# A change to a kernel

A Trainium2 kernel in Tile. Each change is traced through the code before it is run; then its result is given, and at the end why.

## The inputs

From the reference program:

~~~python
D_MODEL = 1024
BATCH = 1
SEQ = 2048
DEPTH = 1
HEAD_DIM = 64
N_SLOTS = 8
GROUP_PATTERNS = ((128, 1), (512, 4), (2048, 16))
N_ATTN_GROUPS = len(GROUP_PATTERNS)
ATTN_WIDTH = N_SLOTS * HEAD_DIM
QKV_WIDTH = N_ATTN_GROUPS * ATTN_WIDTH
BLOCK = 128
SSM_WIDTH = 512
SSM_GROUP = 16
SSM_GROUPS = SSM_WIDTH // SSM_GROUP
SSM_STATE = 64
DT_MIN = 1e-3
DT_MAX = 1e-1
N_BRANCHES = 2
D_IN = 3 * QKV_WIDTH + ATTN_WIDTH + 2 * SSM_WIDTH + N_BRANCHES * D_MODEL
DEEPNORM_ALPHA = (2.0 * DEPTH) ** 0.25
DEEPNORM_BETA = (8.0 * DEPTH) ** -0.25
LN_EPS = 1e-5
kernel_name = "hybrid_dilated_attn_s5_gated_deepnorm"
_drawn_inputs = setup_inputs
def setup_inputs(seed: int = 0) -> dict:
    key = jax.random.key(seed)
    ks = jax.random.split(key, 20)
    f32 = jnp.float32
    def nrm(k, shape, scale):
        return jax.random.normal(k, shape, f32) * scale
    x = jax.random.normal(ks[0], (BATCH, SEQ, D_MODEL), f32)
    w_in = nrm(ks[1], (DEPTH, D_MODEL, D_IN), D_MODEL ** -0.5)
    w_in = w_in.at[:, :, 2 * QKV_WIDTH:3 * QKV_WIDTH].multiply(DEEPNORM_BETA)
    lam_re = -0.5 + nrm(ks[2], (DEPTH, SSM_GROUPS, SSM_STATE), 0.01)
    lam_im = (math.pi * jnp.arange(SSM_STATE, dtype=f32))[None, None, :] + nrm(ks[3], (DEPTH, SSM_GROUPS, SSM_STATE), 0.01)
    log_dt = jax.random.uniform(ks[4], (DEPTH, SSM_GROUPS), f32, math.log(DT_MIN), math.log(DT_MAX))
    b_re = nrm(ks[5], (DEPTH, SSM_GROUPS, SSM_STATE, SSM_GROUP), (2.0 * SSM_GROUP) ** -0.5)
    b_im = nrm(ks[6], (DEPTH, SSM_GROUPS, SSM_STATE, SSM_GROUP), (2.0 * SSM_GROUP) ** -0.5)
    c_re = nrm(ks[7], (DEPTH, SSM_GROUPS, SSM_GROUP, SSM_STATE), (2.0 * SSM_STATE) ** -0.5)
    c_im = nrm(ks[8], (DEPTH, SSM_GROUPS, SSM_GROUP, SSM_STATE), (2.0 * SSM_STATE) ** -0.5)
    d_skip = nrm(ks[9], (DEPTH, SSM_WIDTH), 1.0)
    w_glu = nrm(ks[10], (DEPTH, SSM_WIDTH, SSM_WIDTH), SSM_WIDTH ** -0.5)
    b_glu = nrm(ks[11], (DEPTH, SSM_WIDTH), 0.01)
    w_attn_up = nrm(ks[12], (DEPTH, ATTN_WIDTH, D_MODEL), ATTN_WIDTH ** -0.5)
    w_ssm_up = nrm(ks[13], (DEPTH, SSM_WIDTH, D_MODEL), SSM_WIDTH ** -0.5)
    w_o = nrm(ks[14], (DEPTH, D_MODEL, D_MODEL), DEEPNORM_BETA * D_MODEL ** -0.5)
    ln_g = 1.0 + nrm(ks[15], (DEPTH, D_MODEL), 0.01)
    ln_b = nrm(ks[16], (DEPTH, D_MODEL), 0.01)
    return {"x": x, "w_in": w_in, "lam_re": lam_re, "lam_im": lam_im, "log_dt": log_dt,
            "b_re": b_re, "b_im": b_im, "c_re": c_re, "c_im": c_im, "d_skip": d_skip,
            "w_glu": w_glu, "b_glu": b_glu, "w_attn_up": w_attn_up, "w_ssm_up": w_ssm_up,
            "w_o": w_o, "ln_g": ln_g, "ln_b": ln_b}
def setup_inputs(seed=0):
    import zlib
    import numpy as np
    out = dict(_drawn_inputs(seed))
    spreads = {}
    factors = {'lam_re': 64.0,
     'lam_im': 64.0,
     'log_dt': 64.0,
     'b_re': 64.0,
     'b_im': 64.0,
     'c_re': 64.0,
     'c_im': 64.0,
     'w_glu': 3.421,
     'b_glu': 200.0,
     'ln_g': 187.772,
     'ln_b': 187.404}
    for name, (base, spread) in spreads.items():
        noise = np.random.default_rng([zlib.crc32(name.encode()), seed]).standard_normal(out[name].shape)
        drawn = base * np.exp(spread * noise) if base else spread * noise
        out[name] = __import__('jax').numpy.asarray(drawn.astype(out[name].dtype))
    for name, factor in factors.items():
        out[name] = (out[name] * factor).astype(out[name].dtype)
    return out
~~~

## The kernel

This version passes the check below. Parts that the changes do not touch are left out, as marked.

~~~python
import math
from contextlib import ExitStack
import numpy as np
import concourse.bass as bass
import concourse.tile as tile
from concourse import mybir
from concourse._compat import with_exitstack
F32 = mybir.dt.float32
F32R = mybir.dt.float32r
I32 = mybir.dt.int32
AF = mybir.ActivationFunctionType
OP = mybir.AluOpType
PSUM = bass.MemoryType.PSUM
DRAM = bass.MemoryType.DRAM
SEQ, DM = 2048, 1024
HALF = 1024
NPAIR = 4
# ... lines 18 to 23 left out
def f32_parts(value, bits, count):
    parts, rest = [], value
    for _ in range(count - 1):
        m, e = math.frexp(rest)
        p = math.ldexp(round(math.ldexp(m, bits)), e - bits)
        parts.append(p)
        rest -= p
    parts.append(rest)
    return parts
@with_exitstack
def layer_kernel(ctx, tc, xT, xnat, w_in, w_v, w_up, w_glu, w_o, bglu, lng, lnb,
                 lam_re, lam_im, log_dt, bc_ri, dskip, ident_c, tabs_c, out):
    nc = tc.nc
    V, A, P, T, S = nc.vector, nc.scalar, nc.gpsimd, nc.tensor, nc.sync
    consts = ctx.enter_context(tc.tile_pool(name="consts", bufs=1))
    xpool = ctx.enter_context(tc.tile_pool(name="xpool", bufs=1))
    dram = ctx.enter_context(tc.tile_pool(name="dram", bufs=1, space=DRAM))
    psum = ctx.enter_context(tc.tile_pool(name="psum", bufs=1, space=PSUM))
    wp = ctx.enter_context(tc.tile_pool(name="wp", bufs=1))
    ctx.enter_context(tc.manual_schedule())
    ident = consts.tile([128, 128], F32, name="ident")
    tabs = consts.tile([128, 2, 256], F32, name="tabs")
    bgl = consts.tile([128, 4], F32, name="bgl")
    def load_consts():
        S.dma_start(ident, ident_c)
        S.dma_start(tabs, tabs_c)
        S.dma_start(bgl, bglu)
    def ps_tile(tag, bufs=1):
        return psum.tile([128, 512], F32, name=tag, tag=tag, bufs=bufs)
# ... lines 53 to 61 left out
    ncar = (1, 4, 8)
    carD = [[dram.tile([ncar[g], 128, 4, 128], F32, name=f"carD{p}{g}") for g in range(3)]
# ... lines 64 to 67 left out
        X["l", kt] = xpool.tile([128, HALF], F32R, name=f"xl{kt}", tag=f"x{8 + kt}")
        return X["h", kt], X["l", kt]
    def split_x(kt, raw, parts=1):
        hi, lo = x_tiles(kt)
        for k in range(parts):
            c = slice(k * HALF // parts, (k + 1) * HALF // parts)
            A.copy(hi[:, c], raw[:, c])
            V.tensor_tensor(lo[:, c], raw[:, c], hi[:, c].bitcast(F32), op=OP.subtract)
# ... lines 76 to 82 stand in the diff
        load(0)
        yield
        load(1)
        yield
        for kt in range(8):
            split_x(kt, raws[kt], 1 if kt else 2)
            if kt == 4:
                load_consts()
# ... lines 91 to 93 left out
    def next_x(h, last, raws):
        for kt, w in enumerate(last):
            yield 0.15 * w
            if kt:
                split_x(kt - 1, raws[kt - 1])
        split_x(7, raws[7])
    class Weights:
        def __init__(self, plan):
            self.plan, self.raws, self.splits, self.i = plan, [], [], 0
            self.open = False
        def fetch(self, upto):
            while len(self.raws) < min(upto, len(self.plan)):
                src = self.plan[len(self.raws)]
                n = src.shape[1]
                raw = wp.tile([128, HALF], F32, name="wraw", tag="wraw", bufs=2)
                if len(self.raws) > 1:
                    A.dma_start(raw[:, :n], src)
                else:
                    for c in range(0, n, 512):
                        S.dma_start(raw[:, c:c + 512], src[:, c:c + 512])
                self.raws.append((raw, n))
        def split(self, upto):
            upto = min(upto, len(self.plan))
            self.fetch(upto)
            while len(self.splits) < upto:
                self.begin()
                self.finish()
        def begin(self):
            raw, n = self.raws[len(self.splits)]
            left = len(self.plan) - len(self.splits)
            if left <= 4:
                hi, lo = (mpbox["mp"].tile([128, HALF], F32R, name=f"w{n_}", tag=f"m{2 * left - 1 - k_}")
                          for k_, n_ in enumerate(("hi", "lo")))
            else:
                hi = wp.tile([128, HALF], F32R, name="whi", tag="whi", bufs=2)
                lo = wp.tile([128, HALF], F32R, name="wlo", tag="wlo", bufs=2)
            self.splits.append((hi, lo))
            self.part(0)
        def part(self, k):
            hi, lo = self.splits[-1]
            raw, n = self.raws[len(self.splits) - 1]
            c = slice(k * n // 2, (k + 1) * n // 2)
            A.copy(hi[:, c], raw[:, c])
            P.tensor_tensor(lo[:, c], raw[:, c], hi[:, c].bitcast(F32), op=OP.subtract)
            self.open = k == 0
        def finish(self):
            if self.open:
                self.part(1)
        def take(self):
            self.split(self.i + 1)
            self.finish()
            self.i += 1
            return self.splits[self.i - 1]
        def ahead(self):
            if len(self.splits) <= self.i < len(self.plan):
                self.fetch(self.i + 1)
                self.begin()
        def ahead2(self):
            self.finish()
            self.fetch(self.i + 2)
    def gemm(wts, nkt, mh, ml, evac, outer=False, w=None, k0=0, banks=None):
        hi, lo = w or wts.take()
        last = 3 * nkt - 1
        lead = k0 == 0
        def mms(ps, t, kt):
            cols = slice(t * 512, (t + 1) * 512)
            wc = slice((k0 + kt) * 128, (k0 + kt + 1) * 128)
            for n, (w, m) in enumerate(((hi, mh), (hi, ml), (lo, mh))):
                T.matmul(ps, w[:, wc], m(kt)[:, cols], start=kt == 0 and n == 0, stop=3 * kt + n == last)
        if outer:
            ps = [ps_tile(*(banks[t] if banks else ("proj", 2))) for t in range(2)]
            for kt in range(nkt):
                for t in range(2):
                    mms(ps[t], t, kt)
                if kt == 1:
                    wts.ahead()
                if kt == min(5, nkt - 1):
                    wts.ahead2()
# ... lines 172 to 175 left out
        for t in range(2):
            ps = ps_tile("proj", 2)
            for kt in range(nkt):
                mms(ps, t, kt)
                if kt % 2 == 1:
                    if t == 0 and kt == 1 and lead:
                        wts.ahead()
                    if t == 0 and kt == min(5, nkt - 1) and lead:
                        wts.ahead2()
# ... lines 185 to 188 left out
    def xgemm(wts, evac, outer=False):
        banks = (("oa", 1), ("ob", 1)) if outer == "last" else None
        return gemm(wts, 8, lambda k: X["h", k], lambda k: X["l", k], evac, outer, banks=banks)
# ... lines 192 to 211 left out
    def first_blocks(load, evac):
        wts.fetch(1)
        next(load)
        next(load)
        wts.fetch(2)
        wts.begin()
        next(load)
        wts.finish()
        next(load)
        w = [wts.take(), wts.take()]
        ps = [[ps_tile(*b) for b in (("proj", 2), ("proj", 2))], [ps_tile(*b) for b in (("oa", 1), ("ob", 1))]]
        def mms(blk, kt):
            wc = slice(kt * 128, (kt + 1) * 128)
            for t in range(2):
                cols = slice(t * 512, (t + 1) * 512)
                for n, (a, m) in enumerate(((0, "h"), (0, "l"), (1, "h"))):
                    T.matmul(ps[blk][t], w[blk][a][:, wc], X[m, kt][:, cols],
                             start=kt == 0 and n == 0, stop=kt == 7 and n == 2)
        order = [(k, b) for k in range(6) for b in range(2)] + [(6, 0), (7, 0), (6, 1), (7, 1)]
        for kt, blk in order:
# ... lines 232 to 234 left out
            if (kt, blk) == (2, 1):
                wts.fetch(4)
            yield 6 * 0.216
            if (kt, blk) == (7, 0):
                wts.ahead()
                wts.finish()
# ... lines 241 to 244 left out
    def spread(bulk, load, every):
        for n, w in enumerate(bulk):
# ... lines 247 to 255 left out
    def pview(ap, g):
        return ap.rearrange("c (m b) -> c m b", b=(1, 4, 8)[g])
    def gview(ap, g):
        return ap.rearrange("c (b m) -> c m b", b=(1, 4, 8)[g])
    class Job:
        pass
    def job_proj(ap, wts, h, pair, g):
        j = Job()
        j.h, j.pair, j.g = h, pair, g
# ... lines 265 to 279 stand in the diff
            V.tensor_tensor(j.VA[:, sl, 64:128], src[:, :, 0:64], j.VA[:, sl, 0:64].bitcast(F32), op=OP.subtract)
            V.tensor_tensor(j.VB[:, sl, 0:64], src[:, :, 64:128], j.VB[:, sl, 64:128].bitcast(F32), op=OP.subtract)
        def ev_q(t, ps):
            a, b = ps[0:64], ps[64:128]
            A.copy(gdst(j.QA[0:64], g, t), pview(a, g))
            A.copy(gdst(j.QB[64:128], g, t), pview(b, g))
            V.tensor_tensor(gdst(j.QL[0:64], g, t), pview(a, g),
                            gdst(j.QA[0:64].bitcast(F32), g, t), op=OP.subtract)
            V.tensor_tensor(gdst(j.QL[64:128], g, t), pview(b, g),
                            gdst(j.QB[64:128].bitcast(F32), g, t), op=OP.subtract)
            if t == 1:
                A.dma_start(j.QA[64:128].bitcast(F32), j.QA[0:64].bitcast(F32))
# ... lines 292 to 297 stand in the diff
                            gdst(j.KA[0:64].bitcast(F32), g, t), op=OP.subtract)
            V.tensor_tensor(gdst(j.KB[0:64], g, t), pview(b, g),
                            gdst(j.KB[64:128].bitcast(F32), g, t), op=OP.subtract)
        def ev_v(b, ps):
            sl = slice(2 * b, 2 * b + 2)
            split_v(ps, sl)
            A.copy(vt[:, sl], ps[:, :, 128:256])
# ... lines 305 to 310 stand in the diff
        else:
            yield from v_gemm(g, ev_v)
        jobs.append(j)
    def token_tile(ap, g, i):
        n = (1, 4, 8)[g]
        w = 8 // n
        return ap.rearrange("c (m b) -> c b m", b=n)[:, i // w, 128 * (i % w):128 * (i % w) + 128]
    def v_gemm(g, evac):
        w = [wts.take(), None]
        for grp in range(2):
            ps = [ps_tile("proj", 2).rearrange("t (i c) -> t i c", i=2) for _ in range(2)]
            for half_k in range(2):
                if grp == 0 and half_k == 1:
                    w[1] = wts.take()
                for t in range(4):
                    o = ps[t // 2][:, t % 2]
                    for k4 in range(4):
                        kt = 4 * half_k + k4
                        wc = slice(k4 * 256, (k4 + 1) * 256)
                        for n, (m, wx) in enumerate((("h", 0), ("l", 0), ("h", 1))):
                            T.matmul(o, token_tile(X[m, kt], g, 4 * grp + t), w[half_k][wx][:, wc],
                                     start=kt == 0 and n == 0 and t % 2 == 0, stop=kt == 7 and n == 2,
                                     skip_group_check=True)
# ... lines 334 to 339 stand in the diff
                        evac(2 * grp + t // 2, ps[t // 2])
                    yield 6 * 0.216
# ... lines 342 to 347 stand in the diff
        cst = ap.tile([128, 6, 16], F32, name="cst")
        S.dma_start(cst, bass.AP(tensor=statD[h][pair].tensor, offset=statD[h][pair].offset,
                                 ap=[[16, 128], [2 * HALF, 6], [1, 16]]))
        yield
        nm = cst.rearrange("q (g s) c -> q g s c", g=3)
        M = ap.tile([128, 16], F32, name="cM")
        e = ap.tile([128, 3, 16], F32, name="ce")
        d = ap.tile([128, 3, 16], F32, name="cd")
        V.tensor_tensor(M, nm[:, 0, 0], nm[:, 1, 0], op=OP.min)
        V.tensor_tensor(M, M, nm[:, 2, 0], op=OP.min)
        V.tensor_tensor(e, M[:, None, :].to_broadcast([128, 3, 16]), nm[:, :, 0, :], op=OP.subtract)
        A.activation(e, e, AF.Exp)
        V.tensor_tensor(d, e, nm[:, :, 1, :], op=OP.mult)
# ... lines 361 to 365 left out
        S.dma_start(bass.AP(tensor=coefD[h][pair].tensor, offset=coefD[h][pair].offset,
# ... lines 367 to 369 left out
        o = [og[pair, g] for g in range(3)]
        cB = {}
        def load_coef(g):
            if last:
                cB[g] = ap.tile([128, HALF], F32, name="cB" + "012"[g], tag=("QA", "QB", "QL")[g], bufs=2)
            else:
                cB[g] = ap.tile([128, HALF], F32, name="cB")
            for s in range(2):
                S.dma_start(cB[g][64 * s:64 * s + 64],
                            bass.AP(tensor=coefD[h][pair].tensor,
                                    offset=coefD[h][pair].offset + (2 * g + s) * HALF,
                                    ap=[[0, 64], [1, HALF]]))
        last = h == 1 and pair == NPAIR - 1
        load_coef(0)
        yield
        if last:
# ... lines 386 to 401 stand in the diff
    fins = []
    self_done = object()
    def step_fin():
        for f in list(fins):
            if next(f, self_done) is self_done:
                fins.remove(f)
    def job_attn(ap, j):
        h, pair, g = j.h, j.pair, j.g
        r = DIL[g]
        bias = ap.tile([128, 2, 256], F32, name="bias")
        for s in range(2):
            slope = 2.0 ** (-(2 * pair + s + 1))
            V.tensor_scalar(bias[:, s], tabs[:, 1 if g == 2 else 0], -8.0 * slope * r, None, op0=OP.mult)
        VA, VB = j.VA, j.VB
        def save_car():
            keep = {0: slice(7, 8), 1: slice(1, 8, 2), 2: slice(0, 8)}[g]
            cd = carD[pair][g].rearrange("t k f c -> k t f c")
            S.dma_start(cd[:, :, 0], j.KA.bitcast(F32).rearrange("k (t c) -> k t c", c=128)[:, keep])
            S.dma_start(cd[:, :, 1], j.KB.bitcast(F32).rearrange("k (t c) -> k t c", c=128)[:, keep])
            S.dma_start(cd[:, :, 2], VA[:, keep].bitcast(F32))
            S.dma_start(cd[:, :, 3], VB[:, keep].bitcast(F32))
        prev = {}
        car_idx = {}
        for i in range(8):
            if g == 0:
                prev[i] = "tile" if i else ("car" if h else None)
                car_idx[i] = 0
            elif g == 1:
                prev[i] = "tile" if i % 2 else ("car" if h else None)
                car_idx[i] = i // 2
            else:
# ... lines 433 to 453 stand in the diff
            ps2 = [ps_tile("sca"), ps_tile("scb")]
            qc = slice(i * 128, (i + 1) * 128)
            for s in range(2):
                rows = slice(64 * s, 64 * s + 64)
                def mm(c0, n, k):
                    T.matmul(ps2[s][:, c0:c0 + n], QQ[s][:, qc], k, start=True, stop=False)
                    T.matmul(ps2[s][:, c0:c0 + n], j.QL[rows, qc], k[rows], start=False, stop=True)
# ... lines 461 to 467 stand in the diff
            sx = ap.tile([128, 2, 256], F32, name="Sx", bufs=2)
            Sx[i] = sx
            c = scol(i)
            for s in range(2):
                V.tensor_tensor_reduce(sx[:, s, lo:], ps2[s][:, lo:256], bias[:, s, lo:],
                                       scale=-0.125, scalar=3.0e38, op0=OP.add, op1=OP.min,
                                       accum_out=st[:, 0, s, c:c + 1])
            for s in range(2):
# ... lines 476 to 538 stand in the diff
            yield 0.5
            if step == 2 and h == 0:
# ... lines 541 to 547 stand in the diff
            ps = ps_tile("tr", 2)
            T.transpose(ps[0:32, 0:128], st.rearrange("q a s i -> q (a s i)"), ident)
            st = ap.tile([32, 128], F32, name="sr")
            V.tensor_copy(st, ps[0:32, 0:128])
        fins.append(save_stats(statD[h][pair][g], st, g))
        if g == 2:
            fins.append(fin(ap, h, pair))
        yield 0.2
    def save_stats(dst, st, g):
        yield
# ... lines 558 to 570 stand in the diff
            u3 = ut.rearrange("c (p n) -> c p n", p=16)
            A.copy(u3, ps.rearrange("c (n p) -> c p n", p=16))
            n0 = 64 * h + 32 * t
            A.dma_start(uD[b * 128:(b + 1) * 128, :, n0:n0 + 32], u3)
        return ev
    def u_block(h, b, outer=False):
        return xgemm(wts, u_evac(h, b), outer)
    def za_block(ap, pair):
        def ev(t, ps):
            if t == 0:
                zsil[pair] = ap.tile([128, HALF], F32, name="zs", bufs=1)
            zt = wp.tile([128, 512], F32, name="th", tag="th", bufs=2)
            A.activation(zt, ps, AF.Tanh, scale=0.5)
            V.scalar_tensor_tensor(zsil[pair][:, t * 512:(t + 1) * 512], zt, 1.0, ps, op0=OP.add, op1=OP.mult)
        return xgemm(wts, ev)
    def zs_block(h, b, outer=False):
# ... lines 587 to 595 left out
        yield from xgemm(wts, ev, outer)
        store(1)
    def gate_block(h, d, outer=False, early=False):
        box = {}
        def ev(t, ps):
            cols = slice(t * 512, (t + 1) * 512)
            if early:
                zt = wp.tile([128, 512], F32, name="th", tag="th", bufs=2)
                A.activation(zt, ps, AF.Tanh, scale=0.5)
                A.dma_start(gD[h][d][:, cols], zt)
# ... lines 606 to 608 left out
            A.activation(box["g"][:, cols], ps, AF.Tanh, scale=0.5)
            if t == 1:
                A.dma_start(gD[h][d], box["g"])
        return xgemm(wts, ev, outer)
    plan = []
    for h in range(2):
        plan += [w_in[40 + b] for b in range(4)]
        for pair in range(NPAIR):
            for g in range(3):
                plan += [w_in[12 * m + g * 4 + pair] for m in range(2)]
                if pair % 2 == 0:
                    plan += [w_v[pair // 2, g, k] for k in range(2)]
                else:
                    plan.append((w_in[36 + pair - 1], w_in[44 + pair // 2], w_in[36 + pair])[g])
# ... lines 623 to 627 left out
    plan += gate + gate + (glu + up + fin_o) * 2
    wts = Weights(plan)
    def drain(g):
        for _ in g:
            pass
    BLK = 48 * 0.216
    G = 32
    def s5_tables(sp):
# ... lines 636 to 643 stand in the diff
            used[i] += n
            return arena[i][:, used[i] - n:used[i]]
        def cut3(k):
            return cut(G * k).rearrange("s (g k) -> s g k", g=G)
        def small():
            return cut(G)
        tmp = {}
        def tm(k):
# ... lines 652 to 654 left out
        for nm, src in (("lr", lam_re), ("li", lam_im), ("ld", log_dt)):
            prm[nm] = small()
            S.dma_start(prm[nm], src)
# ... lines 658 to 663 left out
        def sub(o, a, b):
            V.tensor_tensor(o, a, b, op=OP.subtract)
        def ts(o, a, s1, op0, s2=None, op1=None):
            if s2 is None:
# ... lines 668 to 670 left out
        def rnd(o, a):
            ts(o, a, 12582912.0, OP.add)
            ts(o, o, 12582912.0, OP.subtract)
# ... lines 674 to 707 left out
        k, r, r2, sn, cs, q, m0, m1 = (tm(x) for x in ("e0", "e1", "e2", "s0", "s1", "s2", "s3", "s4"))
# ... lines 709 to 792 left out
        for par in range(2):
            rows = slice(64 * par, 64 * par + 64)
# ... lines 795 to 803 left out
        for t in (Q1, Q2, P1, P2):
            n = t.shape[1] * t.shape[2]
            S.dma_start(tabD[:, o:o + n], t.rearrange("s g k -> s (g k)"))
            o += n
        S.dma_start(tabD[:, o:], ks.rearrange("s g n w -> s (g n w)"))
    def s5_views(sp):
        tab = sp.tile([128, 1472], F32, name="tab")
# ... lines 811 to 814 left out
    with tc.tile_pool(name="ap", bufs=1) as ap:
        ub = [u_block(0, b) for b in range(2, 4)]
        interleave(chain([first_blocks(first_x(ap), [u_evac(0, b) for b in range(2)])] + ub
                         + [job_proj(ap, wts, 0, 0, 0)]), 8 * BLK, s5_tables(ap), 29.0)
        pend = None
        for h in range(2):
            bulk = [u_block(1, b, b == 0) for b in range(4)] if h else []
            n = len(bulk)
            for pair in range(NPAIR):
                for g in range(3):
                    if h or pair or g:
                        bulk.append(job_proj(ap, wts, h, pair, g))
                        n += 2 if pair % 2 else 4
                    if pair % 2:
                        bulk.append(zs_block(h, pair // 2) if g == 1 else za_block(ap, pair - 1 + g // 2))
                        n += 1
                    if pend is None:
                        drain(chain(bulk))
                    else:
                        interleave(chain(bulk), n * BLK, pend, 16.0)
                    pend = job_attn(ap, jobs.pop())
                    bulk, n = [], 0
# ... lines 837 to 843 stand in the diff
                           1.2 * BLK, part, 3.0)
        def tail():
            yield from pend
            while fins:
                step_fin()
                yield 1.0
        gates1 = [gate_block(1, d, d == 15 and "last", d < 5) for d in range(16)]
        interleave(chain([zs_block(1, b) for b in range(2, 4)] + gates1[:5]), 7 * BLK, tail(), 34.0)
    gp = ctx.enter_context(tc.tile_pool(name="gp", bufs=1))
    def s5(sp):
        prm = {"dk": sp.tile([128, G], F32, name="p_dk")}
        S.dma_start(prm["dk"], dskip)
        Q1, Q2, P1, P2, ks = s5_views(sp)
        S.dma_start(s5_views.tab, tabD)
        K0D = dram.tile([16, G, 240], F32, name="K0D")
        zt = sp.tile([16, 112], F32, name="zt0")
        V.memset(zt, 0.0)
        S.dma_start(K0D[:, :, 0:112], zt[:, None, :].to_broadcast([16, G, 112]))
        zb = {}
        for nm in ("r0", "i0", "r1", "i1"):
            zb[nm] = sp.tile([128, 192], F32, name="zb" + nm)
            V.memset(zb[nm][:, 0:64], 0.0)
        def setup(c):
            g0 = c * GC
            gs = slice(g0, g0 + GC)
            E = sp.tile([128, GC, 8, 16], F32, name="E")
            E2 = sp.tile([128, GC, 9, 16], F32, name="E2", tag="E2")
            F = sp.tile([128, GC, 9, 16], F32, name="F", bufs=3)
            bc = sp.tile([128, 4, GC, 16], F32, name="p_bc", bufs=2)
            S.dma_start(bc, bc_ri[:, :, gs])
            for k, nm in enumerate(("br", "bi", "cr", "ci")):
                prm[nm] = bc[:, k]
# ... lines 876 to 878 left out
            P.tensor_tensor(E2[:, :, 0:8], bj(Q2, 8), bq(prm["bi"], 8), op=OP.mult)
# ... lines 880 to 883 left out
            P.tensor_tensor(E2, bj(P2, 9), bq(prm["ci"], 9), op=OP.mult)
# ... lines 885 to 890 left out
            MI = sp.tile([128, GC, 128], F32, name="MI", bufs=3)
            MD = sp.tile([128, GC, 128], F32, name="MD", bufs=3)
            for q in range(GC // 4):
                ps = ps_tile("sca")
                for i in range(4):
                    gg = 4 * q + i
                    T.matmul(ps[0:16, i * 128:(i + 1) * 128], E[:, gg, 7, :],
                             F[:, gg, 0:8, :].rearrange("s k c -> s (k c)"), start=True, stop=True)
                k0 = sp.tile([16, 4, 128], F32, name="k0")
                A.copy(k0, ps[0:16].rearrange("c (g m) -> c g m", g=4))
                S.dma_start(K0D[:, g0 + 4 * q:g0 + 4 * q + 4, 112:240], k0)
                yield 1.0
                pt = ps_tile("tr", 2)
                for i in range(4):
                    gg = 4 * q + i
                    T.transpose(pt[:, i * 128:(i + 1) * 128], E[:, gg].rearrange("s j c -> s (j c)"), ident)
                A.copy(MI[:, 4 * q:4 * q + 4], pt.rearrange("c (g m) -> c g m", g=4))
                yield 0.5
            for i in range(8):
                S.dma_start(MD[16 * i:16 * i + 16], K0D[:, gs, 112 - 16 * i:240 - 16 * i])
            yield 0
            for gg in range(GC):
                V.scalar_tensor_tensor(MD[:, gg], ident, prm["dk"][:, g0 + gg:g0 + gg + 1], MD[:, gg],
# ... lines 914 to 917 left out
        def load_u(pg):
            if pg >= 16:
                return
            uT[pg] = sp.tile([128, 2, 2, 128], F32, name="uT", bufs=4)
            for i in range(2):
                ch = (2 * pg + i) * 16
                S.dma_start(uT[pg][:, i], uD[ch:ch + 16].rearrange("c (h j) n -> j c h n", h=2))
# ... lines 925 to 940 left out
        def part_a(pg):
            F, MI, MD = mats[2 * pg // GC]
            U = uT[pg]
            ps = ps_tile("sca")
            for i in range(2):
                T.matmul(ps[:, i * 256:(i + 1) * 256], MI[:, (2 * pg + i) % GC],
                         U[:, i].rearrange("s h n -> s (h n)"), start=True, stop=True)
            BR = sp.tile([128, 2, 128], F32, name="BR", bufs=2)
            BI = sp.tile([128, 2, 128], F32, name="BI", bufs=2)
            for i in range(2):
                rows = slice(64 * i, 64 * i + 64)
                src = ps[:, i * 256:(i + 1) * 256].rearrange("s (h n) -> s h n", h=2)
                A.copy(BR[rows], src[0:64])
                A.copy(BI[rows], src[64:128])
            BRI[pg] = (BR, BI)
        late = []
        def part_b(pg):
            BR, BI = BRI[pg]
            sc = lambda n, w: ks[:, pg, n, w:w + 1]
            D = slice(64, 192)
# ... lines 961 to 969 left out
            for n in range(7):
# ... lines 971 to 973 left out
                Dd = slice(64 - d, 192 - d)
# ... lines 975 to 981 left out
            D1 = slice(63, 191)
            XS = sp.tile([128, 2, 2, 128], F32, name="XS", bufs=2)
            stt(BR[:, 0], r[:, D1], sc(0, 0), BR[:, 0])
            stt(BI[:, 0], i_[:, D1], sc(0, 0), BI[:, 0])
            for i in range(2):
                rows = slice(64 * i, 64 * i + 64)
# ... lines 988 to 992 left out
            def copies():
                for i in range(2):
                    rows = slice(64 * i, 64 * i + 64)
                    A.copy(XS[0:64, i, 0], r[rows, D1])
                    A.copy(XS[64:128, i, 0], i_[rows, D1])
            late.append(copies)
        def part_c(pg):
            F, MI, MD = mats[2 * pg // GC]
            U, XS = uT[pg], XSt[pg]
            Y = sp.tile([128, 2, 2, 128], F32, name="Y", bufs=1)
            py = ps_tile("scb")
            for i in range(2):
                gg = (2 * pg + i) % GC
                o = py[:, i * 256:(i + 1) * 256]
                T.matmul(o, MD[:, gg], U[:, i].rearrange("s h n -> s (h n)"), start=True, stop=False)
                T.matmul(o, F[:, gg, 1:9, :].rearrange("s k c -> s (k c)"),
# ... lines 1009 to 1044 left out
    def yprep(h, pool, tag, w, ring):
        c = math.sqrt(0.044715)
        def one(b):
# ... lines 1048 to 1064 left out
            lo = pool.tile([128, HALF], F32R, name=f"yl{b}", tag=f"{tag}{4 + b}")
# ... lines 1066 to 1076 left out
    def stage_glu(h, sact, stile, zs, L=V):
        late = []
        def ev_e(e, box):
            def ev(t, ps):
                if t == 0:
                    box["hi"], box["lo"] = stile(e)
                cols = slice(t * 512, (t + 1) * 512)
# ... lines 1084 to 1096 left out
                    L.tensor_tensor(box["lo"][:, cols], z, box["hi"][:, cols].bitcast(F32), op=OP.subtract)
# ... lines 1098 to 1106 left out
    def load_act(h, act, atag, raws):
        for p in range(NPAIR):
            hi, lo = atag(2 * p, "ah"), atag(2 * p + 1, "al")
# ... lines 1110 to 1113 left out
    def stage_y(h, act, sact, mact, mtag, gtag, ring):
# ... lines 1115 to 1124 left out
        units = [(0, 0), (1, 0), (0, 1), (1, 1)] + [(d, i) for d in range(2, 8) for i in range(2)]
        ws, ms = {}, {}
        for d, i in units:
# ... lines 1128 to 1131 left out
            src = (act, sact)[i]
            lead = (d, i) in ((0, 0), (1, 1)) or d > 1 and not i
            for t in range(2):
                cols = slice(t * 512, (t + 1) * 512)
# ... lines 1136 to 1157 left out
    V.tensor_scalar(bgl_h, bgl, 0.5, None, op0=OP.mult)
    def token_rows(ap_, h, tt):
        return ap_[1024 * h + 128 * tt:1024 * h + 128 * tt + 128]
    LN = {}
    def load_ln():
        for i, (nm, src) in enumerate((("g", lng), ("b", lnb))):
            LN[nm] = gp.tile([128, DM], F32, name="ln" + nm, tag=f"a{i}")
# ... lines 1165 to 1179 left out
    def stage_c(h, mact, final):
        banks = (("proj", 2), ("proj", 2), ("tr", 2), ("tr", 2), ("sca", 1), ("scb", 1), ("oa", 1), ("ob", 1))
        ps = {}
        def mms(tt, q, half_k, w):
# ... lines 1184 to 1186 left out
            pc = slice(q % 2 * 256, q % 2 * 256 + 256)
# ... lines 1188 to 1193 left out
        def done(tt, q):
            x = Hs[tt]
            cols = slice(q * 256, (q + 1) * 256)
# ... lines 1197 to 1237 left out
        V.tensor_tensor(t, y, y, op=OP.mult)
        V.tensor_tensor(t, t, ve, op=OP.mult)
        V.tensor_scalar(t, t, -0.5, 1.5, op0=OP.mult, op1=OP.add)
        V.tensor_tensor(o, y, t, op=OP.mult)
# ... lines 1242 to 1279 left out
        for pp in range(2):
            (A if pp and tt == 7 else S).dma_start(rows[64 * pp:64 * pp + 64], x[64 * pp:64 * pp + 64])
    mpbox = {}
    def s5_side():
        with tc.tile_pool(name="sp", bufs=1) as sp:
            yield from s5(sp)
        mpbox["mp"] = ctx.enter_context(tc.tile_pool(name="mp", bufs=1))
# ... lines 1287 to 1291 left out
    def tags(pool, base, off, dt=F32R):
        return lambda k, nm="ld": pool.tile([128, HALF], dt, name=f"{nm}{k}", tag=f"{base}{off + k}")
# ... lines 1294 to 1301 left out
    xr, zs, ar = [], {0: [], 1: []}, {0: [], 1: []}
    gates0 = [gate_block(0, d, d == 0) for d in range(16)]
    def load_x0(kt):
        xr.append(gp.tile([128, HALF], F32, name=f"xr{kt}", tag=f"a{kt}"))
# ... lines 1306 to 1386 left out
    for nm in ("lam_re", "lam_im"):
# ... lines 1388 to 1417 left out
~~~

## The check

Each version is built for the chip and then run in the instruction-level simulator with its race detector on. The run must end, and the outputs must be finite and agree with the reference within bounds. A version can fail by a data race, a semaphore race, a deadlock, NaN or inf, wrong values, a read of memory that it has not written, or a refusal by the build. The simulator fills memory that was never written with NaN and refuses most reads of bytes that still belong to an earlier tile. Tile gives a tile its slot at its first write; tiles of one tag take their slots in the order in which the code first writes them, while other ready work may be reordered; a deadlock over slots is found when the kernel is built.

## Change 1, to the kernel above

~~~diff
--- before.py
+++ after.py
@@ -76,7 +76,7 @@
     def first_x(pool):
         raws = {}
         def load(kt):
-            raws[kt] = pool.tile([128, HALF], F32, name="og", bufs=4)
+            raws[kt] = pool.tile([128, HALF], F32, name="og", bufs=5)
             for c in range(0, HALF, 512 if kt == 0 else HALF):
                 n = 512 if kt == 0 else HALF
                 S.dma_start(raws[kt][:, c:c + n], xT[0, kt][:, c:c + n])
@@ -265,15 +265,13 @@
         j.QA = ap.tile([128, HALF], F32R, name="QA", bufs=2)
         j.QB = ap.tile([128, HALF], F32R, name="QB", bufs=2)
         j.QL = ap.tile([128, HALF], F32R, name="QL", bufs=2)
-        j.KA = ap.tile([128, HALF], F32R, name="KA", bufs=2)
-        j.KB = ap.tile([128, HALF], F32R, name="KB", bufs=2)
+        j.KC = [ap.tile([128, 10, 128], F32R, name=nm, bufs=2) for nm in ("KA", "KB")]
+        j.KA, j.KB = (k[:, 2:].rearrange("k t c -> k (t c)") for k in j.KC)
         j.VA = ap.tile([128, 8, 128], F32R, name="VA", bufs=2)
         j.VB = ap.tile([128, 8, 128], F32R, name="VB", bufs=2)
         vt = ap.tile([128, 8, 128], F32, name="VT", bufs=1)
         odd = pair % 2
         vd = vD[h][pair // 2][g].rearrange("k (i c) -> k i c", i=8)
-        if odd:
-            S.dma_start(vt, vd)
         def split_v(src, sl):
             A.copy(j.VA[:, sl, 0:64], src[:, :, 0:64])
             A.copy(j.VB[:, sl, 64:128], src[:, :, 64:128])
@@ -292,6 +290,8 @@
                 A.dma_start(j.QB[0:64].bitcast(F32), j.QB[64:128].bitcast(F32))
         def ev_k(t, ps):
             a, b = ps[0:64], ps[64:128]
+            if t and not odd:
+                wts.begin()
             A.copy(gdst(j.KA[0:64], g, t), pview(a, g))
             A.copy(gdst(j.KB[64:128], g, t), pview(b, g))
             V.tensor_tensor(gdst(j.KA[64:128], g, t), pview(a, g),
@@ -305,6 +305,13 @@
             if b == 3:
                 A.dma_start(vd, vt)
         yield from xgemm(wts, ev_q)
+        if h:
+            n = min(2, ncar[g])
+            for s in range(2):
+                S.dma_start(j.KC[s][:, :n].bitcast(F32),
+                            carD[pair][g].rearrange("n k f c -> k n f c")[:, :n, s])
+        if odd:
+            S.dma_start(vt, vd)
         yield from xgemm(wts, ev_k)
         if odd:
             split_v(vt, slice(0, 8))
@@ -334,6 +341,8 @@
                     if (grp, half_k) in ((0, 0), (1, 1)):
                         if t == 0:
                             wts.ahead()
+                            if grp == 0:
+                                wts.finish()
                         if t == 1:
                             wts.ahead2()
                     if half_k and t % 2:
@@ -342,6 +351,7 @@
     jobs = []
     og = {}
     zsil = {}
+    FQ = 2
     def fin(ap, h, pair):
         yield
         yield
@@ -386,16 +396,24 @@
             yield
             load_coef(1)
             load_coef(2)
+        def both(o, b, op):
+            n = o.shape[1] * FQ // 4
+            V.tensor_tensor(o[:, :n], o[:, :n], b[:, :n], op=op)
+            if FQ < 4:
+                P.tensor_tensor(o[:, n:], o[:, n:], b[:, n:], op=op)
         for g in range(3):
             yield
-            V.tensor_tensor(gview(o[g], g), gview(o[g], g), pview(cB[g], g), op=OP.mult)
+            both(gview(o[g], g), pview(cB[g], g), OP.mult)
             if g < 2 and not last:
                 yield
                 load_coef(g + 1)
+        yield
         for g in (1, 2):
-            V.tensor_tensor(pview(o[0], g), pview(o[0], g), gview(o[g], g), op=OP.add)
+            both(pview(o[0], g), gview(o[g], g), OP.add)
+            yield
             yield
         V.scalar_tensor_tensor(o[0], o[0], 4.0, zsil[pair], op0=OP.mult, op1=OP.mult)
+        yield
         yield
         S.dma_start(attnD[h][pair], o[0])
         yield
@@ -433,21 +451,22 @@
                 prev[i] = "car" if h else None
                 car_idx[i] = i
         car = {}
-        def load_car(i, what):
+        def load_k(i):
+            if prev[i] == "car" and car_idx[i] + 2 < ncar[g]:
+                n = car_idx[i] + 2
+                for s in range(2):
+                    S.dma_start(j.KC[s][:, n % 2].bitcast(F32), carD[pair][g][n][:, s])
+        def load_v(i):
             if 0 <= i < 8 and prev[i] == "car":
-                n = "kv".index(what)
-                car[what, i] = ap.tile([128, 2, 128 if n else 256], F32R, name="car" + what, bufs=2)
-                S.dma_start(car[what, i][:, :, 0:128].bitcast(F32), carD[pair][g][car_idx[i]][:, 2 * n:2 * n + 2])
-                if not n:
-                    for s in range(2):
-                        P.tensor_copy(car[what, i][:, s, 128:256], KK[s][:, i * 128:(i + 1) * 128].bitcast(F32))
+                car[i] = ap.tile([128, 2, 128], F32R, name="carv", bufs=2)
+                S.dma_start(car[i].bitcast(F32), carD[pair][g][car_idx[i]][:, 2:4])
         st = ap.tile([128, 2, 2, 8], F32, name="st", bufs=2)
-        PT = ap.tile([128, 2, 2, 6, 128], F32R, name="PT")
-        Sx, O = {}, {}
+        PT = ap.tile([128, 2, 2, 4, 128], F32R, name="PT")
+        Sx = {}
         KK = (j.KA, j.KB)
         QQ = (j.QA, j.QB)
         VV = (VA, VB)
-        og[pair, g] = ap.tile([128, HALF], F32, name="og", bufs=4)
+        og[pair, g] = ap.tile([128, HALF], F32, name="og", bufs=5)
         def scol(i):
             return (i if g != 1 else (i % 2) * 4 + i // 2)
         def scores(i):
@@ -461,7 +480,7 @@
                 if prev[i] == "tile":
                     mm(0, 256, KK[s][:, (i - 1) * 128:(i + 1) * 128])
                 elif prev[i] == "car":
-                    mm(0, 256, car["k", i][:, s])
+                    mm(0, 256, j.KC[s][:, car_idx[i] % 2:i + 3:i + 2 - car_idx[i] % 2])
                 else:
                     mm(128, 128, KK[s][:, qc])
             lo = 0 if prev[i] else 128
@@ -476,63 +495,33 @@
                 A.activation(sx[:, s, lo:], sx[:, s, lo:], AF.Exp, scale=-1.0, bias=st[:, 0, s, c:c + 1],
                              accum_out=st[:, 1, s, c:c + 1])
         def transposes(i):
-            ps = ps_tile("tr", 2)
-            p3 = ps.rearrange("k (s b c) -> k s b c", s=2, b=2)
-            wrap = i % 3 == 0
+            p3 = ps_tile("tr", 2).rearrange("k (s b c) -> k s b c", s=2, b=2)
+            lo = 0 if prev[i] else 1
             for s in range(2):
-                for b in range(2):
-                    if b == 0 and not prev[i]:
-                        continue
-                    T.transpose(p3[:, s, 1 - b if wrap else b, :], Sx[i][:, s, b * 128:(b + 1) * 128], ident)
-            if prev[i]:
-                src = p3
-                sel = slice(0, 6, 5) if wrap else slice((2 * i - 1) % 6, (2 * i - 1) % 6 + 2)
-            else:
-                src = p3[:, :, 0 if wrap else 1]
-                sel = 2 * i % 6
-            A.copy(PT[:, 0, :, sel], src)
-            V.tensor_tensor(PT[:, 1, :, sel], src, PT[:, 0, :, sel].bitcast(F32), op=OP.subtract)
+                for b in range(lo, 2):
+                    T.transpose(p3[:, s, b], Sx[i][:, s, b * 128:(b + 1) * 128], ident)
+            pos = slice(2 * (i % 2) + lo, 2 * (i % 2) + 2)
+            A.copy(PT[:, 0, :, pos], p3[:, :, lo:])
+            V.tensor_tensor(PT[:, 1, :, pos], p3[:, :, lo:], PT[:, 0, :, pos].bitcast(F32), op=OP.subtract)
         def pv(i):
-            if i % 2 == 0:
-                for k, tag in enumerate(("oa", "ob")):
-                    O[k] = ps_tile(tag).rearrange("v (x n) -> v x n", x=2)
-            pc, pp = 2 * i % 6, (2 * i - 1) % 6
-            units = []
-            if prev[i] == "car":
-                units.append((None, i, pp, 1))
-            elif prev[i] == "tile":
-                if i % 2 == 0:
-                    units.append((i - 1, i, pp, 1))
-                else:
-                    units.append((i - 1, i - 1, pp - 1, 2))
-            if i % 2 == 1 or i == 7 or prev[i + 1] != "tile":
-                units.append((i, i, pc, 1))
-            for kt, q, pos, n in units:
-                for s in range(2):
-                    w = car["v", i][:, s] if kt is None else VV[s][:, kt]
-                    for x in range(n):
-                        first = O.get(("n", s, i // 2), True)
-                        if n == 1:
-                            T.matmul(O[s][:, :, q % 2 * 128:q % 2 * 128 + 128], w, PT[:, :, s, pos], start=first, stop=False, skip_group_check=True)
-                        else:
-                            T.matmul(O[s][:, x], w, PT[:, x, s, pos:pos + 2], start=first, stop=False, skip_group_check=True)
-                        O["n", s, i // 2] = False
-            if i % 2 == 1:
-                ot = ap.tile([128, 2, 256], F32, name="ot")
-                cols = slice((i - 1) * 128, (i + 1) * 128)
-                for s in range(2):
-                    o, e = slice(64 * s, 64 * s + 64), slice(64 - 64 * s, 128 - 64 * s)
-                    A.copy(ot[o], O[s][e])
-                    V.tensor_tensor(ot[o], O[s][o], ot[o], op=OP.add)
-                P.tensor_tensor(og[pair, g][:, cols], ot[:, 0], ot[:, 1], op=OP.add)
-        if prev[0] == "car":
-            load_car(0, "k")
-            yield 0.5
-            yield 0.3
+            O = ps_tile(("oa", "ob")[i % 2]).rearrange("v (s x n) -> v s x n", s=2, x=2)
+            first = True
+            for s in range(2):
+                for b in range(0 if prev[i] else 1, 2):
+                    w = VV[s][:, i] if b else car[i][:, s] if prev[i] == "car" else VV[s][:, i - 1]
+                    T.matmul(O[:, s], w, PT[:, :, s, 2 * (i % 2) + b], start=first, stop=False, skip_group_check=True)
+                    first = False
+            ot = ap.tile([128, 2, 128], F32, name="ot", bufs=2)
+            half = (slice(0, 64), slice(64, 128))
+            for s in range(2):
+                A.copy(ot[half[s]], O[half[1 - s], s])
+            for s in range(2):
+                V.tensor_tensor(ot[half[s]], O[half[s], s], ot[half[s]], op=OP.add)
+            P.tensor_tensor(og[pair, g][:, i * 128:(i + 1) * 128], ot[:, 0], ot[:, 1], op=OP.add)
         for step in range(10):
             if step < 8:
                 scores(step)
-                load_car(step + 1, "k")
+                load_k(step)
             yield 0.5
             if 1 <= step <= 8:
                 transposes(step - 1)
@@ -541,7 +530,7 @@
                 save_car()
             if step >= 2:
                 pv(step - 2)
-            load_car(step - 1, "v")
+            load_v(step - 1)
             step_fin()
             yield 0.5
         if g == 0:
@@ -558,13 +547,12 @@
         if g == 0:
             S.dma_start(dst.rearrange("a s (i q) -> (a s i) q", q=128), st)
             return
-        for a in range(2):
-            for s in range(2):
-                if g == 1:
-                    S.dma_start(dst[a, s].rearrange("(f q b) -> q f b", f=2, b=4),
-                                st[:, a, s].rearrange("q (f b) -> q f b", f=2))
-                else:
-                    S.dma_start(dst[a, s].rearrange("(q b) -> q b", b=8), st[:, a, s])
+        s4 = st.rearrange("q a s i -> q (a s) i")
+        if g == 2:
+            S.dma_start(dst.rearrange("a s (q b) -> q (a s) b", b=8), s4)
+            return
+        for f in range(2):
+            S.dma_start(dst.rearrange("a s (f q b) -> q (a s) f b", f=2, b=4)[:, :, f], s4[:, :, 4 * f:4 * f + 4])
     def u_evac(h, b):
         def ev(t, ps):
             ut = wp.tile([128, 512], F32, name="th", tag="th", bufs=2)
@@ -636,8 +624,8 @@
         prm = {}
         for nm, src in (("lr", lam_re), ("li", lam_im), ("ld", log_dt)):
             prm[nm] = None
-        big = sp.tile([128, 3, HALF], F32, name="PT")
-        arena = [big[:, k] for k in range(3)] + [sp.tile([128, HALF], F32, name="zs", bufs=1)]
+        big = sp.tile([128, 2, HALF], F32, name="PT")
+        arena = [big[:, k] for k in range(2)] + [sp.tile([128, HALF], F32, name=nm, bufs=1) for nm in ("zs", "cB")]
         used = [0] * 4
         def cut(n):
             i = min(k for k in range(4) if used[k] + n <= HALF)
@@ -837,7 +825,8 @@
             if h == 0:
                 raws = []
                 for kt, tag in enumerate(("QA", "QB", "QL", "KA", "KB", "VA", "VB", "og")):
-                    raws.append(ap.tile([128, HALF], F32, name=f"xr{kt}", tag=tag, bufs=4 if tag == "og" else 2))
+                    n = 1280 if tag[0] == "K" else HALF
+                    raws.append(ap.tile([128, n], F32, name=f"xr{kt}", tag=tag, bufs=5 if tag == "og" else 2)[:, :HALF])
                 part = iter_until(pend, 3.0)
                 zs = [zs_block(0, b, b == 3 and "last") for b in range(2, 4)]
                 interleave(chain([spread(zs[0], lambda k: S.dma_start(raws[k], xT[1, k]), 1), next_x(1, zs[1], raws)]),
~~~

### Trace

1. The diff, in order.
 - `og` goes from 4 to 5 slots in `first_x`, `job_attn` and the `xr` list.
 - `KA`/`KB` become ten-block tiles `j.KC`. Blocks 0 and 1 hold carries, and `j.KA`/`j.KB` view blocks 2 to 9. The `VT` load moves after `ev_q`.
 - `ev_k` calls `wts.begin()` at t = 1 on even pairs. `v_gemm` adds a `finish()`.
 - h = 1 loads the first carries into `KC`.
 - `fin` splits its work between Vector and GpSimd and gains yields.
 - `load_car` becomes `load_k` and `load_v`. `PT` shrinks from 6 to 4 positions.
 - `transposes` and `pv` are rewritten; `pv` uses one bank per block.
 - `save_stats` merges its DMAs.
 - The `s5_tables` arena becomes two `PT` parts, `zs` and `cB`.
 - `xr` tiles on the K tags become 1280 wide.

2. Space in `ap`, bytes per partition: K tags +2 × 2 × 1024 = +4096; `og` +4096; `PT` 12288 to 8192 = −4096; `cark` (2048 × 2 slots) −4096. `ot` is 2048 × 1 against 1024 × 2, and `carv` is unchanged. The net is 0, so the pool does not grow.

3. Does the arena still fit? Before it was 3 + 1 rows of 1024; now `big` is [128, 2, 1024] plus `zs` and `cB`, again four rows for `used = [0] * 4`. `PT` in attention is 2·2·4·128 = 2048 elements, equal to `big`. `cB` has one slot; its next tile is written in `fin`, much later in the code. Some table lines are left out, but the printed views keep their shapes.

4. `begin()` at t = 1 of K. Let i be the index of V0 after K's `take()`.
 - At kt = 1, `ahead()` begins V0; splits = i+1.
 - At kt = 5, `ahead2()` finishes V0 and fetches raws up to i+2.
 - In `ev_k(1)`, `raws[i+1]` exists, so V1's part 0 is begun. With two `whi` slots V1 takes K's slot.
 - Can that wait for ever? `mms` for t = 1 needs only K's weights, x and a `proj` bank freed by the t = 0 evacuation. The call that invokes `evac` is in left-out lines, but its `ps` argument is that finished sum. The A copy therefore waits on matmuls that need nothing later.
 - `take()` in `v_gemm` then runs `finish()`, whose `splits[-1]` is V1, and returns V0, which is already complete.
 - At grp 0, t = 0, `len(splits) = i + 1` with the new i, so `ahead()` does nothing. `ahead2()` fetches the following weight.
 - At (1, 1), `ahead()` takes V0's slot after V0's last reads in (1, 0). No half is left unwritten.

5. Carry coverage in h = 1.
 - g = 0: n = 1 fills block 0. Only i = 0 reads it, through `0:3:2`, which is blocks 0 and 2.
 - g = 1: n = 2. i = 0 reads 0 and 2, then `load_k` writes carry 2 into block 0. i = 2 (index 1) reads `1:5:3`, blocks 1 and 4. i = 4 (index 2) reads `0:7:6`, blocks 0 and 6. i = 6 reads `1:9:7`, blocks 1 and 8.
 - g = 2: i = 7 reads `1:10:8`, blocks 1 and 9. Carry 7 came from `load_k(5)`, as 5 + 2 < 8; `load_k(6)` stops.
 - Each block i+2 is K block i. Each overwrite follows `scores` of its reader in the code, and Tile orders that pair. Every read is of written bytes.

6. Who fills `carD`? `save_car` at step 2 of the same pair and group with h = 0, which precedes the h = 1 projection. Source `[:, :n, s]` is [128, n, 128], matching `KC[s][:, :n]`; f = 0 and 1 are KA and KB.

7. Operand shapes in `scores`: output [128, 256], moving [128, 2, 128]. The old `O[s][:, x]` with `PT[:, x, s, pos:pos + 2]` had the same pairing and 256 columns, one bank half. `k[rows]` matches `QL[rows]` in start partition.

8. `transposes` and `pv`. With carry, i = 0 writes PT positions 0 and 1, i = 1 writes 2 and 3, and i = 2 reuses 0 and 1. In h = 0, i = 0 with no previous has lo = 1: position 1 is written, and `pv(0)` reads only b = 1. `transposes(2)` at step 3 precedes `pv(1)`, but that reads 2 and 3. `pv(0)`, at step 2, precedes the overwrite.

9. Accumulation bits. The bank is [s, x, 128] = 512 fp32. Only the first matmul has `start`. The Trainium skill's PSUM page says `first_mm` clears bits over the whole bank, and later matmuls overwrite where a bit is clear. So s = 1's first matmul overwrites and b = 1 adds. s = 0 sums hi and lo rows `O[0:64, 0] + O[64:128, 0]`; s = 1 likewise from its own columns. `VA` holds hi in columns 0:64 and `VB` in 64:128, so the halves match. One operand of each Vector add is PSUM, and the GpSimd add is SBUF only.

10. `load_v(step - 1)` loads block i at step i+1, before `pv(i)` at step i+2. Two slots suffice: `pv(i-2)` ran at step i.

11. `both` in `fin`. For g = 2, shape[1] = 128, so n = 64: Vector takes m 0 to 63, GpSimd 64 to 127. The elements are disjoint and both views are cut at the same m. For the sums, `pview(o[0])` halves are contiguous. GpSimd sees SBUF only, and the following `scalar_tensor_tensor` is ordered by Tile.

12. Do the extra yields make `zs` (one slot) block? Before the final multiply the printed yields are 2 + 1 + 1 + 5 + 1 + 4 = 14, plus any in the two left-out spans. So it runs at about `step_fin` 18 after the even pair's last job. The next `zs` write is in `za_block(ap, pair)`, bulk of (odd, 2), at about 2.5 of 3 blocks, beside attention (odd, 1). That is about 13 of 16 units, where eight of its ten `step_fin` calls have run, 18 in all. The old user comes first, by a narrow margin. The pacing inside `interleave` is left out.

13. `og`: the sixth live tile is (next pair, 2), written by its `pv(0)` after 20 calls. The final DMA from `o[0]` is at call 17 plus left-out yields, and `o[1]` frees earlier. Five slots hold.

14. `save_stats`: `statD` strides are a = 2048 and s = 1024, so `(a s)` merges. g = 2 gives [128, 4, 8] on both sides. g = 1 gives [128, 4, 4], with f = i % 2 and b = i // 2, matching `scol`. Its DMA runs at the second `step_fin`, ahead of `cst` at the third.

15. Weighing: no printed line yields a fault. The riskiest access is the two-block strided K read, closed by `car_idx[i] % 2:i + 3:i + 2 - car_idx[i] % 2` together with the load of n = idx + 2. The next risk is the `zs` margin. The forecast is that the version passes.

Verdict before the run: it passes the check (chance of passing: 83 in 100).

### Result

The version passed the check.

## Why change 1 passed

A near version deadlocked:

~~~text
DeadlockException: Deadlock detected!
Tile og_3140 (needed by I-3313, InstTensorTensor from kernel.py::539) is waiting for a slot of tag 'og' (without tag= or offset=, a tile's tag is its name) of pool 'ap' (bufs=4); all of that tag's slots are held by og_1117, og_1710, og_2288, og_2688.
Tile ot_3393 (needed by I-3394, InstTensorCopy from kernel.py::537) is waiting for a slot of tag 'ot' (without tag= or offset=, a tile's tag is its name) of pool 'ap' (bufs=1); all of that tag's slots are held by ot_3308.
[cut]
~~~

From that version to this one (the hunks that bear on the fault; 5 others are left out):

~~~diff
--- before.py
+++ after.py
@@ -77,5 +77,5 @@
         raws = {}
         def load(kt):
-            raws[kt] = pool.tile([128, HALF], F32, name="og", bufs=4)
+            raws[kt] = pool.tile([128, HALF], F32, name="og", bufs=5)
             for c in range(0, HALF, 512 if kt == 0 else HALF):
                 n = 512 if kt == 0 else HALF
@@ -347,5 +352,5 @@
     og = {}
     zsil = {}
-    FE = P
+    FQ = 2
     def fin(ap, h, pair):
         yield
@@ -392,21 +397,22 @@
             load_coef(1)
             load_coef(2)
+        def both(o, b, op):
+            n = o.shape[1] * FQ // 4
+            V.tensor_tensor(o[:, :n], o[:, :n], b[:, :n], op=op)
+            if FQ < 4:
+                P.tensor_tensor(o[:, n:], o[:, n:], b[:, n:], op=op)
         for g in range(3):
             yield
-            a, b = gview(o[g], g), pview(cB[g], g)
-            n = a.shape[1] // 2
-            for k in range(2):
-                FE.tensor_tensor(a[:, k * n:k * n + n], a[:, k * n:k * n + n], b[:, k * n:k * n + n], op=OP.mult)
-                if g < 2 and not last or not k:
-                    yield
+            both(gview(o[g], g), pview(cB[g], g), OP.mult)
             if g < 2 and not last:
+                yield
                 load_coef(g + 1)
+        yield
         for g in (1, 2):
-            a, b = pview(o[0], g), gview(o[g], g)
-            n = a.shape[1] // 2
-            for k in range(2):
-                FE.tensor_tensor(a[:, k * n:k * n + n], a[:, k * n:k * n + n], b[:, k * n:k * n + n], op=OP.add)
-                yield
+            both(pview(o[0], g), gview(o[g], g), OP.add)
+            yield
+            yield
         V.scalar_tensor_tensor(o[0], o[0], 4.0, zsil[pair], op0=OP.mult, op1=OP.mult)
+        yield
         yield
         S.dma_start(attnD[h][pair], o[0])
@@ -446,19 +452,20 @@
                 car_idx[i] = i
         car = {}
-        def load_car(i, what):
+        def load_k(i):
+            if prev[i] == "car" and car_idx[i] + 2 < ncar[g]:
+                n = car_idx[i] + 2
+                for s in range(2):
+                    S.dma_start(j.KC[s][:, n % 2].bitcast(F32), carD[pair][g][n][:, s])
+        def load_v(i):
             if 0 <= i < 8 and prev[i] == "car":
-                n = "kv".index(what)
-                car[what, i] = ap.tile([128, 2, 128 if n else 256], F32R, name="car" + what, bufs=2)
-                S.dma_start(car[what, i][:, :, 0:128].bitcast(F32), carD[pair][g][car_idx[i]][:, 2 * n:2 * n + 2])
-                if not n:
-                    for s in range(2):
-                        P.tensor_copy(car[what, i][:, s, 128:256], KK[s][:, i * 128:(i + 1) * 128].bitcast(F32))
+                car[i] = ap.tile([128, 2, 128], F32R, name="carv", bufs=2)
+                S.dma_start(car[i].bitcast(F32), carD[pair][g][car_idx[i]][:, 2:4])
         st = ap.tile([128, 2, 2, 8], F32, name="st", bufs=2)
-        PT = ap.tile([128, 2, 2, 6, 128], F32R, name="PT")
-        Sx, O = {}, {}
+        PT = ap.tile([128, 2, 2, 4, 128], F32R, name="PT")
+        Sx = {}
         KK = (j.KA, j.KB)
         QQ = (j.QA, j.QB)
         VV = (VA, VB)
-        og[pair, g] = ap.tile([128, HALF], F32, name="og", bufs=4)
+        og[pair, g] = ap.tile([128, HALF], F32, name="og", bufs=5)
         def scol(i):
             return (i if g != 1 else (i % 2) * 4 + i // 2)
@@ -489,61 +496,31 @@
                              accum_out=st[:, 1, s, c:c + 1])
         def transposes(i):
-            ps = ps_tile("tr", 2)
-            p3 = ps.rearrange("k (s b c) -> k s b c", s=2, b=2)
-            wrap = i % 3 == 0
+            p3 = ps_tile("tr", 2).rearrange("k (s b c) -> k s b c", s=2, b=2)
+            lo = 0 if prev[i] else 1
             for s in range(2):
-                for b in range(2):
-                    if b == 0 and not prev[i]:
-                        continue
-                    T.transpose(p3[:, s, 1 - b if wrap else b, :], Sx[i][:, s, b * 128:(b + 1) * 128], ident)
-            if prev[i]:
-                src = p3
-                sel = slice(0, 6, 5) if wrap else slice((2 * i - 1) % 6, (2 * i - 1) % 6 + 2)
-            else:
-                src = p3[:, :, 0 if wrap else 1]
-                sel = 2 * i % 6
-            A.copy(PT[:, 0, :, sel], src)
-            V.tensor_tensor(PT[:, 1, :, sel], src, PT[:, 0, :, sel].bitcast(F32), op=OP.subtract)
+                for b in range(lo, 2):
+                    T.transpose(p3[:, s, b], Sx[i][:, s, b * 128:(b + 1) * 128], ident)
+            pos = slice(2 * (i % 2) + lo, 2 * (i % 2) + 2)
+            A.copy(PT[:, 0, :, pos], p3[:, :, lo:])
+            V.tensor_tensor(PT[:, 1, :, pos], p3[:, :, lo:], PT[:, 0, :, pos].bitcast(F32), op=OP.subtract)
         def pv(i):
-            if i % 2 == 0:
-                for k, tag in enumerate(("oa", "ob")):
-                    O[k] = ps_tile(tag).rearrange("v (x n) -> v x n", x=2)
-            pc, pp = 2 * i % 6, (2 * i - 1) % 6
-            units = []
-            if prev[i] == "car":
-                units.append((None, i, pp, 1))
-            elif prev[i] == "tile":
-                if i % 2 == 0:
-                    units.append((i - 1, i, pp, 1))
-                else:
-                    units.append((i - 1, i - 1, pp - 1, 2))
-            if i % 2 == 1 or i == 7 or prev[i + 1] != "tile":
-                units.append((i, i, pc, 1))
-            for kt, q, pos, n in units:
-                for s in range(2):
-                    w = car["v", i][:, s] if kt is None else VV[s][:, kt]
-                    for x in range(n):
-                        first = O.get(("n", s, i // 2), True)
-                        if n == 1:
-                            T.matmul(O[s][:, :, q % 2 * 128:q % 2 * 128 + 128], w, PT[:, :, s, pos], start=first, stop=False, skip_group_check=True)
-                        else:
-                            T.matmul(O[s][:, x], w, PT[:, x, s, pos:pos + 2], start=first, stop=False, skip_group_check=True)
-                        O["n", s, i // 2] = False
-            if i % 2 == 1:
-                ot = ap.tile([128, 2, 256], F32, name="ot")
-                cols = slice((i - 1) * 128, (i + 1) * 128)
-                for s in range(2):
-                    o, e = slice(64 * s, 64 * s + 64), slice(64 - 64 * s, 128 - 64 * s)
-                    A.copy(ot[o], O[s][e])
-                    V.tensor_tensor(ot[o], O[s][o], ot[o], op=OP.add)
-                P.tensor_tensor(og[pair, g][:, cols], ot[:, 0], ot[:, 1], op=OP.add)
-        if prev[0] == "car":
-            load_car(0, "k")
-            yield 0.5
-            yield 0.3
+            O = ps_tile(("oa", "ob")[i % 2]).rearrange("v (s x n) -> v s x n", s=2, x=2)
+            first = True
+            for s in range(2):
+                for b in range(0 if prev[i] else 1, 2):
+                    w = VV[s][:, i] if b else car[i][:, s] if prev[i] == "car" else VV[s][:, i - 1]
+                    T.matmul(O[:, s], w, PT[:, :, s, 2 * (i % 2) + b], start=first, stop=False, skip_group_check=True)
+                    first = False
+            ot = ap.tile([128, 2, 128], F32, name="ot", bufs=2)
+            half = (slice(0, 64), slice(64, 128))
+            for s in range(2):
+                A.copy(ot[half[s]], O[half[1 - s], s])
+            for s in range(2):
+                V.tensor_tensor(ot[half[s]], O[half[s], s], ot[half[s]], op=OP.add)
+            P.tensor_tensor(og[pair, g][:, i * 128:(i + 1) * 128], ot[:, 0], ot[:, 1], op=OP.add)
         for step in range(10):
             if step < 8:
                 scores(step)
-                load_car(step + 1, "k")
+                load_k(step)
             yield 0.5
             if 1 <= step <= 8:
@@ -849,5 +826,6 @@
                 raws = []
                 for kt, tag in enumerate(("QA", "QB", "QL", "KA", "KB", "VA", "VB", "og")):
-                    raws.append(ap.tile([128, HALF], F32, name=f"xr{kt}", tag=tag, bufs=4 if tag == "og" else 2))
+                    n = 1280 if tag[0] == "K" else HALF
+                    raws.append(ap.tile([128, n], F32, name=f"xr{kt}", tag=tag, bufs=5 if tag == "og" else 2)[:, :HALF])
                 part = iter_until(pend, 3.0)
                 zs = [zs_block(0, b, b == 3 and "last") for b in range(2, 4)]
~~~

The tightest place in the near version is the reuse of `og` slots. While one pair's `fin` runs, its three `og` tiles stay live and the next pair writes its own. In the near version `fin` took the g = 1 add in two halves with a yield each. By the printed yields the second half, the last read of `o[1]`, falls at call 14 of `step_fin` or later.

With `bufs=4` the fifth tile is first written in `pv(1)` of the next pair's g = 1, at step 3, because the near version's `pv` writes `og` only at odd i. That is after 10 + 3 = 13 calls. Its slot is therefore needed before the code that frees one. The message shows this: `og_3140` waits on four holders, likely three of one pair and the first of the next. `I-3313` is likely the GpSimd add into `og`, and `FE = P` puts the freeing adds behind it. The `ot` wait, with `bufs=1`, likely follows, because that add reads `ot_3308`.

This version writes `bufs=5`, so the sixth tile comes after 22 calls. By the printed yields `both` frees `o[1]` at call 11 and the store is at call 17. The rule, slots given at first write in code order, comes from the stated check and the message. Four slots with the new `fin`: not run.

On a chip. No chip run of this version is shown, and a pass in the simulator leaves that open.

The trace in hindsight. Step 13 decided it: it tested the `og` slots against the pace of `fin` and closed them with five. One number there is false: "after 20 calls". `pv(0)` runs at step 2, after the two earlier jobs' ten calls each and steps 0 and 1 of its own, so 22; the margin is larger than stated. Step 4 also names the wrong evacuation: `proj` has two banks, so K's t = 1 sum needs only the bank that Q's t = 1 evacuation frees, and the conclusion of step 4 stands. Step 15 ranked the strided K read and `zs` as the risks, while the near version broke at `og`. Steps 12 and 13 rested on left-out yields in `fin`, and 12 also on the pacing inside `interleave`; step 4 took the call of `evac` from left-out lines. The pass settles these for the build and simulator, including the `begin()` order and the `zs` margin.

To carry over. When a change adds yields to a generator that is stepped beside later jobs, count the calls up to its last read of each pooled tile and compare with the call at which the tile beyond the tag's slots is first written.
